# A change to a kernel

A Trainium2 kernel in raw Bass. Each change is traced through the code before it is run; then its result is given, and at the end why.

## The inputs

From the reference program:

~~~python
D_MODEL = 1024
BATCH = 1
SEQ = 128
DEPTH = 2
DEC_BATCH = 1
DEC_SEQ = 1024
PAST_LEN = 256
GRID_W = 64
N_EVEN = (DEPTH + 1) // 2
N_ODD = DEPTH // 2
MOD_CHUNKS = 6
EPS = 1e-6
CONV_DIM = D_MODEL // 2
CONV_W = 3
N_Q_HEADS = 8
N_KV_HEADS = 2
GQA_GROUP = N_Q_HEADS // N_KV_HEADS
HEAD_DIM = (D_MODEL // 2) // N_Q_HEADS
WINDOW = 128
ATTN_BLOCK = 128
ROPE_BASE = 10000.0
AB_IN = 3 * CONV_DIM + (N_Q_HEADS + 2 * N_KV_HEADS) * HEAD_DIM
AB_OUT = CONV_DIM + N_Q_HEADS * HEAD_DIM
GLA_HEADS = 4
GLA_DK = (D_MODEL // 2) // GLA_HEADS
GLA_DV = D_MODEL // GLA_HEADS
GLA_RANK = 16
GLA_GATE_NORM = 16.0
GLA_CHUNK = 64
GLA_IN = 2 * GLA_HEADS * GLA_DK + 2 * GLA_HEADS * GLA_DV + 2 * GLA_RANK
D_FF = 4 * D_MODEL
NEG_INF = -1e30
kernel_name = 'hybrid_diffusion_conv_swa_gla_step'
_drawn_inputs = setup_inputs
def setup_inputs(seed: int = 0) -> dict:
    key = jax.random.key(seed)
    ks = jax.random.split(key, 24)
    f32 = jnp.float32
    def nrm(k, shape, s):
        return jax.random.normal(k, shape, f32) * s
    return {
        'x_prompt': nrm(ks[0], (BATCH, SEQ, D_MODEL), 1.0),
        'x_sample': nrm(ks[1], (DEC_BATCH, DEC_SEQ, D_MODEL), 1.0),
        'cache_k': nrm(ks[2], (DEC_BATCH, N_EVEN, PAST_LEN, N_KV_HEADS, HEAD_DIM), 1.0),
        'cache_v': nrm(ks[3], (DEC_BATCH, N_EVEN, PAST_LEN, N_KV_HEADS, HEAD_DIM), 1.0),
        'state_fwd': nrm(ks[4], (DEC_BATCH, N_ODD, GLA_HEADS, GLA_DK, GLA_DV), 0.5),
        'state_bwd': nrm(ks[5], (DEC_BATCH, N_ODD, GLA_HEADS, GLA_DK, GLA_DV), 0.5),
        'c': nrm(ks[6], (DEC_BATCH, D_MODEL), 1.0),
        'c_ctx': nrm(ks[7], (D_MODEL,), 1.0),
        'mod_w': nrm(ks[8], (DEPTH, D_MODEL, MOD_CHUNKS * D_MODEL), D_MODEL ** -0.5),
        'mod_b': nrm(ks[9], (DEPTH, MOD_CHUNKS * D_MODEL), 0.02),
        'norm_g': 1.0 + nrm(ks[10], (DEPTH, 4, D_MODEL), 0.05),
        'ab_w_in': nrm(ks[11], (N_EVEN, D_MODEL, AB_IN), D_MODEL ** -0.5),
        'conv_w': nrm(ks[12], (N_EVEN, CONV_W, CONV_DIM), CONV_W ** -0.5),
        'attn_sink': nrm(ks[13], (N_EVEN, N_Q_HEADS), 1.0),
        'ab_w_out': nrm(ks[14], (N_EVEN, AB_OUT, D_MODEL), AB_OUT ** -0.5),
        'gla_w_in': nrm(ks[15], (N_ODD, D_MODEL, GLA_IN), D_MODEL ** -0.5),
        'gla_gate_w': nrm(ks[16], (N_ODD, 2, GLA_RANK, GLA_HEADS * GLA_DK), GLA_RANK ** -0.5),
        'gla_gate_b': nrm(ks[17], (N_ODD, 2, GLA_HEADS * GLA_DK), 0.1),
        'gla_norm_g': 1.0 + nrm(ks[18], (N_ODD, GLA_DV), 0.05),
        'gla_w_out': nrm(ks[19], (N_ODD, GLA_HEADS * GLA_DV, D_MODEL), (GLA_HEADS * GLA_DV) ** -0.5),
        'mlp_w1': nrm(ks[20], (DEPTH, D_MODEL, D_FF), D_MODEL ** -0.5),
        'mlp_w2': nrm(ks[21], (DEPTH, D_FF, D_MODEL), D_FF ** -0.5),
    }
def setup_inputs(seed=0):
    import zlib
    import numpy as np
    out = dict(_drawn_inputs(seed))
    spreads = {}
    factors = {'cache_k': 3.552,
     'cache_v': 3.131,
     'state_fwd': 25.86,
     'state_bwd': 29.274,
     'attn_sink': 8.0,
     'gla_norm_g': 8.595}
    for name, (base, spread) in spreads.items():
        noise = np.random.default_rng([zlib.crc32(name.encode()), seed]).standard_normal(out[name].shape)
        drawn = base * np.exp(spread * noise) if base else spread * noise
        out[name] = __import__('jax').numpy.asarray(drawn.astype(out[name].dtype))
    for name, factor in factors.items():
        out[name] = (out[name] * factor).astype(out[name].dtype)
    return out
~~~

## The kernel

This version passes the check below. Parts that the changes do not touch are left out, as marked.

~~~python
from contextlib import ExitStack, contextmanager
import numpy as np
import concourse.bass as bass
from concourse import mybir
ALU = mybir.AluOpType
ACT = mybir.ActivationFunctionType
F32 = mybir.dt.float32
F32R = mybir.dt.float32r
U8 = mybir.dt.uint8
AX_X = mybir.AxisListType.X
P = 128
D = 1024
DC = D // P
TILES = 9
# ... lines 15 to 17 left out
GN = GT * P
# ... lines 19 to 23 left out
HD = 64
# ... lines 25 to 28 left out
GH = 4
DV = 256
# ... lines 31 to 34 left out
LEVELS = [64, 32, 16, 8, 4, 2, 1]
# ... lines 36 to 46 left out
    def last(self, sem, lag=0):
# ... lines 48 to 51 left out
    def next(self, sem, n=1):
# ... lines 53 to 58 left out
        before = dict(self.n)
# ... lines 60 to 67 left out
def build(nc, io):
    base = 16512
    Q = TILES * D * 4
    RA, RB, RC, RD = (base + i * Q for i in range(4))
    RW = base + 4 * Q
    PANEL = D * 4
    RS = RW + 3 * SLOTS * PANEL
# ... lines 75 to 112 left out
    gq = at("gq", [P, TILES, GH, P], F32, RD)
    gk = at("gk", [P, TILES, GH, P], F32, RD + Q // 2)
    gv = at("gv", [P, TILES, D], F32, RB)
    bc_f = at("bc_f", [P, TILES, GH, P], F32, RA)
    bc_b = at("bc_b", [P, TILES, GH, P], F32, RC)
# ... lines 118 to 146 left out
    st = [at(f"st{i}", [P, GH, DV], F32, w + 4096 * i) for i in range(2)]
    gap = [at(f"gap{i}", [P, 4, GH * P // 2], F32, o) for i, o in enumerate((w + 8192, w + 12288, w + 36864)[:3])]
    xx = [[at(f"xx{i}{x}", [P, GH, P], F32, w + 16384 + 4096 * i + 2048 * x) for x in range(2)] for i in range(2)]
    og = [at(f"og{i}", [P, D], F32, o) for i, o in enumerate((w + 45056, RS))]
    qh = at("qh", [P, GH, P], F32, w + 24576)
    kh = at("kh", [P, GH, P], F32, w + 26624)
    khn = [at(f"khn{i}", [P, GH, P], F32, w + 28672 + 2048 * i) for i in range(2)]
    att = [at(f"att{i}", [P, GH, P], F32, w + 32768 + 2048 * i) for i in range(2)]
# ... lines 155 to 161 left out
    gw = [at(f"gw{i}", [3 * ZR, GH * P], F32, o) for i, o in enumerate((w + 41984, RK + 3104))]
    gw_r = [at(f"gw_r{i}", [3 * ZR, GH * P], F32R, o) for i, o in enumerate((w + 41984, RK + 3104))]
    gw_h = [at(f"gw_h{i}", [3 * ZR, GH * P], F32R, w + 37376 + 2048 * i) for i in range(2)]
    masks = at("masks", [P, len(LEVELS), P], F32, RS)
    tot_b = at("tot_b", [P, TILES, GH], F32, RS + 8704)
    dec = at("dec", [P, 2 * TILES, GH], F32, RS + 8864)
    rs4 = at("rs4", [P, TILES, 2, GH], F32, RK + 6304)
# ... lines 169 to 184 left out
    og_d = io["og_scratch"]
    with ExitStack() as ctx:
        ps = ctx.enter_context(nc.psum_tensor("ps", [P, 8, 512], F32))
        psf = ps[:, :, :].rearrange("p b n -> p (b n)")
        def sem(name):
            return ctx.enter_context(nc.semaphore(name))
# ... lines 191 to 258 left out
        y_last = sem("y_last")
        og_out = [sem(f"og_out{i}") for i in range(2)]
        sp_gate = sem("sp_gate")
        og_in = [sem(f"og_in{i}") for i in range(2)]
        gla_in = sem("gla_in")
        mask_in = sem("mask_in")
        gz_done = [sem(f"gz_done{i}") for i in range(2)]
        gz_read = [sem(f"gz_read{i}") for i in range(2)]
        r_hi = sem("r_hi")
        gw_hi = sem("gw_hi")
        gw_lo = sem("gw_lo")
        g_ln = sem("g_ln")
        g_neg = sem("g_neg")
        g_sum = sem("g_sum")
        d_ready = sem("d_ready")
        e_ready = sem("e_ready")
        xt_ready = sem("xt_ready")
        gram_ready = sem("gram_ready")
        gram_taken = sem("gram_taken")
        diag_ready = sem("diag_ready")
        khn_t = sem("khn_t")
        khn_ready = sem("khn_ready")
        ob_ready = sem("ob_ready")
        ob_taken = sem("ob_taken")
        upd_ready = sem("upd_ready")
        st_ready = sem("st_ready")
        st_in = sem("st_in")
        st_out = sem("st_out")
        o_ready = sem("o_ready")
        o_sum = sem("o_sum")
        o_sq = sem("o_sq")
        o_rcp = sem("o_rcp")
        o_gate = sem("o_gate")
        o_nrm = sem("o_nrm")
        ot_ready = sem("ot_ready")
        gm_hi = sem("gm_hi")
        gm_lo = sem("gm_lo")
        dec_ready = sem("dec_ready")
        gla_free = sem("gla_free")
        block = ctx.enter_context(nc.Block())
        N_CONST = 6
        O_BANK, TURN_BANK, ROWS_BANK, ROPE_BANK, KC_BANK = 3, 3, 2, 7, 5
        ROUNDS = 2 * KINDS - 2
        LATE = ROUNDS * DC
        IN_PANELS = 2 + 4 + 3 * CC
        UNITS = IN_PANELS * GROUPS
        CONV_UNIT = 6 * GROUPS
        PAIRS = 4 * TILES
        FIRST_USED = DC
        TURN_RING = (5, 6, 7, 3)
        RING = len(TURN_RING)
        TURN_MODS, COND_BANK = 4, 4
        PIECES = 2 * GROUPS
        MIXED = [(g, part) for g in range(GROUPS) for part in (1, 0)]
        MIX_CHUNKS = tuple(range(CC, DC)) + tuple(range(CC))
# ... lines 314 to 319 stand in the diff
            return [0] if b == 0 else [x for x in (b - 1, b, b + 1) if 1 <= x < TILES]
        def pair_of_unit(u):
            return u - CONV_UNIT if u >= CONV_UNIT else None
        def pair_width(p):
            b = p // 4
            return (len(own_tiles(b)) + (2 if b else 0)) * P
        def s_bank(u):
            return psf[:, (4 + 2 * u) * 512:(6 + 2 * u) * 512]
        def weights(p):
            return (prob_0, prT_0) if p < 4 else (prob, prT)
        def wide(x):
            return x[:, :, :].rearrange("p t n -> p (t n)")
        mod_unit = [u for u in range(2, CONV_UNIT) for _ in range(2)]
        for s in range(UNITS - CONV_UNIT):
            late_burst = s // 3 % 3 == 2
            last = s >= UNITS - CONV_UNIT - 3
            mod_unit += [CONV_UNIT + s] * ((2, 2, 0) if last else (0, 2, 2) if late_burst else (2, 1, 1))[s % 3]
        assert len(mod_unit) == LATE
        def mods_after(u):
            return [k for k in range(LATE) if mod_unit[k] == u]
        def rows_after(u):
            return [q for q in range(ROUNDS) if mod_unit[DC * q + DC - 1] + 1 == u]
        def rope_after(u):
# ... lines 343 to 353 left out
        def acc(t):
            return psf[:, 0:2 * 512] if t == GT else psf[:, (2 + 2 * t) * 512:(4 + 2 * t) * 512]
# ... lines 356 to 369 left out
        def z_step(q, step):
            i, s = divmod(q - step - Z_FIRST, 4)
            return i if s == 0 and 0 <= i < 2 * GH else None
# ... lines 373 to 383 left out
        def _(sp):
            T = Tally()
            sp.dma_start(rows3[0:DC, :], io["c_ctx"].rearrange("(r n) -> r n", n=P)).then_inc(cond_in, 16)
            sp.dma_start(rows3[DC:2 * DC, :], io["c"].rearrange("b (r n) -> (b r) n", n=P)).then_inc(cond_in, 16)
            sp.dma_start(ident[:], io["c_ident"]).then_inc(cond_in, 16)
            sp.sem_inc(pan_used, SLOTS - 1)
            fed = [0]
            def feed(pieces, slot=None):
# ... lines 392 to 394 left out
                sp.wait_ge(pan_used, T.next(pan_used))
                sp.sem_inc(sp_gate, 1)
                for lo, up, c0, c1, src in pieces:
                    dst = p_raw[s][lo:up, c0:c1] if c1 == DC else p_raw[s][lo:up, :, c0:c1]
                    sp.dma_start(dst, src).then_inc(pan_in[s], 16)
# ... lines 400 to 423 left out
            def late_mod(k):
                if k >= MODS:
                    sp.wait_ge(modp_used, FIRST_USED + k - MODS + 1)
# ... lines 427 to 429 left out
                sp.dma_start(mod_p[k % MODS][:], src).then_inc(modp_landed[k % MODS], 16)
            def first_mod(b):
                sp.dma_start(mod_w[b][:], io["mod_w"][0][P * b:P * (b + 1), 0:2 * D]).then_inc(mod_landed[b], 16)
            def first_x(n):
                if n == 0:
                    sp.dma_start(x_in[:, 0, :], io["x_prompt"][0]).then_inc(first_in[0], 16)
                    sp.dma_start(x_in[:, 1:3, :], io["x_sample"][0, 0:2 * P].rearrange("(t p) d -> p t d", p=P)).then_inc(
                        first_in[0], 16)
                else:
                    sp.dma_start(x_in[:, 3 * n:3 * n + 3, :], io["x_sample"][0, GN * n - P:GN * (n + 1) - P].rearrange(
# ... lines 440 to 453 left out
            for dst, src in ((cosT[:], io["c_cos"]), (sinT[:], io["c_sin"]), (rot[:], io["c_rot"])):
                sp.dma_start(dst, src).then_inc(rope_in, 16)
            for dst, src in ((kc_n[:], io["cache_k"][0, 0].rearrange("(t p) h d -> p t (h d)", p=P)),
                             (v_c[:], io["cache_v"][0, 0].rearrange("(t p) h d -> p t (h d)", p=P)),
                             (band[:, 0, :], io["c_band"][:, 0, :]), (band[:, 2, :], io["c_band"][:, 1, :])):
                sp.dma_start(dst, src).then_inc(att_in, 16)
# ... lines 460 to 467 left out
            sp.wait_ge(modp_used, FIRST_USED + LATE)
            sp.sem_inc(pan_used, 1)
            feed(out_rows(0, out_chunk(0, 3)))
            def load_x(layer, n):
                if layer == 0:
                    if n == 0:
                        sp.dma_start(xt[0][:, 0, :], io["x_prompt"][0]).then_inc(x_loaded[0], 16)
                        sp.dma_start(xt[0][:, 1:3, :], io["x_sample"][0, 0:2 * P].rearrange("(t p) d -> p t d", p=P)).then_inc(
                            x_loaded[0], 16)
                    else:
                        sp.dma_start(xt[0][:, 3 * n:3 * n + 3, :], io["x_sample"][0, GN * n - P:GN * (n + 1) - P].rearrange(
                            "(t p) d -> p t d", p=P)).then_inc(x_loaded[n], 16)
                else:
                    sp.dma_start(xt[1][:, 3 * n:3 * n + 3, :], x_d[3 * n:3 * n + 3].rearrange("t p d -> p t d")).then_inc(
                        x_loaded[n], 16)
            def out_panels(layer, first):
                for p in range(first, OP_PANELS):
                    feed(out_rows(layer, out_chunk(layer, p)))
                    if p in (5, 9, 13):
                        if p == 5 and layer == 0:
                            sp.wait_ge(mix_lo, PIECES)
                        load_x(layer, (p - 5) // 4)
            def mlp_panels(layer):
# ... lines 491 to 493 left out
                    feed([(0, P, 0, DC, w1[f])])
                def down(f):
                    feed([(0, P, 0, DC, w2[f])])
                for g in range(GROUPS):
                    n = UNROLLED[layer][g]
                    for f in range(n):
                        up(f)
                        if g or f:
                            down((f - 1) % NF)
                    with T.loop(sp, (NF - n) // 2, [(pan_used, 4)]) as i:
                        for f in range(2):
                            up(i * 2 + (n + f))
                            down(i * 2 + (n + f - 1))
                down(NF - 1)
            out_panels(0, 4)
            mlp_panels(0)
            gla = io["gla_w_in"][0]
            feed([(0, P, ZR * j, ZR * (j + 1), gla[:, GLA_IN - ZR:].rearrange("(k p) n -> p k n", p=P)) for j in range(3)])
            for f in range(8):
                feed([(0, P, 0, DC, columns(gla[:, 0:3 * D], f))])
            for q in range(2 * OP_PANELS):
                c, part = q % DC, 1 if value_panels(q) else 2
                feed([(0, P, 0, DC, gla[P * c:P * (c + 1), part * D:(part + 1) * D].rearrange("p (c n) -> p c n", n=P))])
            sp.wait_ge(g_sum, 2 * GH)
# ... lines 518 to 523 stand in the diff
            sp.wait_ge(upd_ready, updates_done(2 * (TILES - 1)))
            feed(out_rows(1, 2))
            sp.wait_ge(o_ready, 2 * (TILES - 1))
            sp.wait_ge(st_out, 32)
            out_panels(1, 3)
            mlp_panels(1)
            for t in range(6, TILES):
# ... lines 531 to 538 stand in the diff
            out = []
            for a, tile in enumerate(TURNS):
                for level in range(NL):
                    if LEVELS[level] > 1:
                        out.append(("S", tile, level))
                    out.append(("M", tile, level))
                    if level == 1 and a:
                        out += closing(TURNS[a - 1])
                    if level == 2 and tile != 1:
                        out.append(("k1", tile, 0))
                if tile:
                    out.append(("q1", tile, 0))
            return out + closing(TURNS[-1])
        factor_at = {x: i for i, x in enumerate(factor_order())}
        FACTORS = len(factor_at)
        def gap_order():
            out = []
            for kind, tile, level in factor_order():
                if kind == "M":
                    out.append(("g", tile, level))
                elif kind in ("k0", "q1"):
                    out.append((kind, tile, 0))
            return out
        gap_at = {x: i for i, x in enumerate(gap_order())}
        def gap_user(kind, tile, level):
            return factor_at[("M" if kind == "g" else kind, tile, level)]
# ... lines 565 to 568 left out
        def halves(t, level):
            return t.rearrange("p h (b s n) -> p (h b) s n", s=2, n=LEVELS[level])
        E_BANK = (2, 7)
        def factor(m):
            return ps[:, E_BANK[m % 2], :].rearrange("p (h n) -> p h n", h=GH)
        def by_parity(m, s):
            return m[:, :, :].rearrange("p (m s) n -> p m s n", s=2)[:, :, s, :]
        def turned_o(s):
            return psf[:, 0:2 * 512].rearrange("p (m s n) -> p m s n", s=2, n=P)[:, :, s, :]
        def pool_gla(pool):
            pool.wait_ge(g_sum, 2 * GH)
            pool.wait_ge(pan_used, SLOTS + FEEDS_TO_GLA - 2)
            gaps = gap_order()
            for r, (kind, tile, level) in enumerate(gaps):
# ... lines 583 to 585 left out
                if kind in ("k0", "q1"):
                    b = bc_b if kind == "q1" else bc_f
                    ref = tot_b[:, tile].unsqueeze(2) if kind == "q1" else b[:, tile, :, P - 1:P]
                    nc.gpsimd.tensor_tensor(plain(out), b[:, tile], ref.broadcast_to([P, GH, P]), ALU.subtract).then_inc(d_ready, 1)
                    continue
                n = LEVELS[level]
# ... lines 592 to 602 left out
        def _(pool):
# ... lines 604 to 610 left out
            for tile in range(TILES):
                if tile:
                    pool.wait_ge(o_sum, tile)
                pool.wait_ge(og_in[tile % 2], 16 * (tile // 2 + 1))
                if tile >= 2:
                    pool.wait_ge(ot_ready, tile - 1)
                nc.gpsimd.tensor_tensor(oo[tile % 2][:], o_b[tile][:], og[tile % 2][:], ALU.mult).then_inc(o_gate, 1)
                pool.wait_ge(o_gate, tile + 1)
                pool.wait_ge(o_rcp, tile + 1)
                x = oo[tile % 2][:].rearrange("p (h v) -> p h v", h=GH)
                nc.gpsimd.tensor_tensor(x, x, rs4[:, tile, 1, :].unsqueeze(2).broadcast_to([P, GH, DV]), ALU.mult).then_inc(o_nrm, 1)
# ... lines 622 to 632 left out
        def _(act):
# ... lines 634 to 679 left out
            def unit_take(u):
                p, n = divmod(u, GROUPS)
                b = u % UNIT_BANKS
                cols = slice(GN * n, GN * (n + 1))
                src = ps[:, b, 0:GN]
                act.wait_ge(unit_done[b], u // UNIT_BANKS + 1)
                if p < 6:
                    dst = k_t[:, cols] if p == 0 else v_t[:, cols] if p == 1 else q_t[:, p - 2, cols]
# ... lines 688 to 705 left out
                nc.scalar.activation(c_cv[:, cols], src, ACT.Copy).then_inc(unit_read[b], 1)
# ... lines 707 to 744 left out
            def mixed_hi(i):
                g, part = MIXED[i]
                cols = slice(GN * g, GN * (g + 1))
                if part == 0:
                    act.wait_ge(conv_m, GROUPS * (CC - 1) + g + 1)
                    act.wait_ge(cache_out, 32)
                    nc.scalar.activation(conv_hi[:, :, cols], conv_f[:, :, cols], ACT.Copy).then_inc(mix_hi, 1)
                else:
                    if g:
                        act.wait_ge(ao_taken, PAIRS)
                    nc.scalar.activation(at_hi[g][:], q_t[:, :, cols], ACT.Copy).then_inc(mix_hi, 1)
# ... lines 756 to 907 left out
            def qk_take(p, n):
# ... lines 909 to 914 left out
                else:
                    dst, scale = (gq, P ** -0.5) if p < 5 else (gk, 1.0)
# ... lines 917 to 947 left out
            def og_take(g):
                for t in range(GT):
# ... lines 950 to 952 left out
                    if i >= 2:
                        act.wait_ge(og_out[i % 2], 16 * (i // 2))
                    nc.scalar.activation(og_s[i % 2][:], acc(t), ACT.Silu).then_inc(acc_read[t], 1)
                    act.wait_ge(acc_read[t], T.next(acc_read[t]))
                    act.dma_start(og_d[3 * g + t], og_s[i % 2][:]).then_inc(og_out[i % 2], 16)
# ... lines 958 to 999 left out
            def decays():
                act.wait_ge(g_sum, 2 * GH)
                nc.scalar.activation(dec[:, 0:TILES, :], bc_f[:, :, :, P - 1], ACT.Exp, scale=1 / GATE_NORM)
                nc.scalar.activation(dec[:, TILES:2 * TILES, :], tot_b[:], ACT.Exp, scale=1 / GATE_NORM).then_inc(dec_ready, 1)
            def exp_factor(kind, tile, level=0):
# ... lines 1005 to 1017 left out
                else:
                    r = gap_at[("g", tile, level)]
                    act.wait_ge(d_ready, r + 1)
                    n = LEVELS[level]
# ... lines 1022 to 1026 left out
            def turn_take_k(bank):
                n = turns[0]
                turns[0] += 1
                act.wait_ge(khn_t, n + 1)
                if n >= 2:
                    act.wait_ge(upd_ready, updates_done(n - 1))
                nc.scalar.activation(khn[n % 2][:].rearrange("p h n -> p (h n)"), ps[:, bank, :], ACT.Copy).then_inc(khn_ready, 1)
            def o_take(a):
                act.wait_ge(ob_ready, a + 1)
                nc.scalar.activation(o_b[TURNS[a]][:], psf[:, 3 * 512:5 * 512], ACT.Copy).then_inc(ob_taken, 1)
            for a, tile in enumerate(TURNS):
                for level in range(NL):
                    if LEVELS[level] > 1:
                        exp_factor("S", tile, level)
                    exp_factor("M", tile, level)
                    if level == 0:
                        if a >= 2:
                            act.wait_ge(ob_ready, a - 1)
                        act.wait_ge(gram_ready, 8 * a + 1)
                        nc.scalar.activation(att[a % 2][:].rearrange("p h n -> p (h n)"), ps[:, 0, :], ACT.Copy,
                                             scale=2.0).then_inc(diag_ready, 1)
                    if level == 0 and a:
                        turn_take_k(3)
                    if level == 1 and a:
                        for x in closing(TURNS[a - 1]):
                            exp_factor(*x)
                    if level == 2 and tile != 1:
                        exp_factor("k1", tile)
                    if level == 3 and a == 0:
                        decays()
                    if level == 2 and a == 2:
                        act.wait_ge(st_ready, 1)
                        act.dma_start(io["new_state_bwd"][0, 0].rearrange("h k v -> k h v"), st[0][:]).then_inc(st_out, 16)
                    if level == 6 and a:
                        o_take(a - 1)
                if tile:
# ... lines 1063 to 1072 stand in the diff
                act.dma_start(og[tile % 2][:], og_d[tile]).then_inc(og_in[tile % 2], 16)
            def head_norm(tile):
                if tile:
                    act.wait_ge(o_sum, tile)
                for h in range(GH):
                    last = nc.scalar.activation(junk_n[:, h * DV:(h + 1) * DV], o_b[tile][:, h * DV:(h + 1) * DV], ACT.Square,
                                                accum_out=rs4[:, tile, 0, h:h + 1])
                own(last)
                nc.scalar.activation(rs4[:, tile, 1, :], rs4[:, tile, 0, :], ACT.Sqrt, bias=eps[:, 0:1],
                                     scale=1.0 / DV).then_inc(o_sq, 1)
            def gated_hi(tile):
                act.wait_ge(ot_ready, tile + 1)
# ... lines 1085 to 1096 stand in the diff
                head_norm(tile)
                if tile + 2 < TILES - 1:
                    turn_take_k((2, 7)[tile % 2])
                if tile and tile + 1 < TILES:
# ... lines 1101 to 1108 stand in the diff
            for t in range(GT):
                post_square(1, 1, 2, t)
            act.wait_ge(cache_out, 32)
            act.wait_ge(st_out, 32)
        @block.vector
        def _(dve):
            T = Tally()
            V = nc.vector
            def own(ins):
                ins.then_inc(dve_own, 1)
                dve.wait_ge(dve_own, T.next(dve_own))
            V.memset(ones[:], 1.0).then_inc(dve_set, 1)
            V.memset(eps[:], EPS).then_inc(dve_set, 1)
            V.memset(csil[:], 0.0).then_inc(dve_set, 1)
            dve.sem_inc(sq_ready, 2)
            T.add(sq_ready, 2)
            def split_lo(s, width=P):
                dve.wait_ge(pan_hi, T.next(pan_hi))
                V.tensor_tensor(p_lo[s][:, :, 0:width], p_raw[s][:, :, 0:width], p_hi[s][:, :, 0:width].bitcast(F32),
                                ALU.subtract).then_inc(pan_lo, 1)
            def first_scale(g):
                for t in range(GT):
                    i = GT * g + t
# ... lines 1132 to 1177 left out
            def rope(r):
                x, cols = rope_piece(r)
# ... lines 1180 to 1182 left out
                V.tensor_tensor(rt2[:], ps[:, ROPE_BANK, :], sinT[:, cols], ALU.mult).then_inc(rope_read, 1)
                own(V.tensor_tensor(x, x, cosT[:, cols], ALU.mult))
# ... lines 1185 to 1187 left out
            def conv(u):
                i, part, n = (u - CONV_UNIT) // 9, (u - CONV_UNIT) // 3 % 3, u % GROUPS
                cols = slice(GN * n, GN * (n + 1))
# ... lines 1191 to 1205 left out
                if part == 2:
# ... lines 1207 to 1210 left out
                    else:
                        V.tensor_tensor(conv_f[:, i, cols], y_cv[:, GN * n + 2:GN * (n + 1) + 2], c_cv[:, cols],
                                        ALU.mult).then_inc(conv_m, 1)
            def maxima(p):
# ... lines 1215 to 1217 left out
                for u in range(2):
                    last = None
                    for i, tile in enumerate(own_tiles(b)):
                        if b and tile != b:
                            cols = s_bank(u)[:, (i + 2) * P:(i + 3) * P]
                            last = V.tensor_tensor(cols, cols, band[:, tile - b + 1, :], ALU.add)
# ... lines 1224 to 1237 left out
            def mixed_lo(i):
                g, part = MIXED[i]
                cols = slice(GN * g, GN * (g + 1))
                dve.wait_ge(mix_hi, i + 1)
                if part == 0:
                    V.tensor_tensor(conv_lo[:, :, cols], conv_f[:, :, cols], conv_hi[:, :, cols].bitcast(F32),
                                    ALU.subtract).then_inc(mix_lo, 1)
                else:
                    V.tensor_tensor(at_lo[g][:], q_t[:, :, cols], at_hi[g][:].bitcast(F32), ALU.subtract).then_inc(mix_lo, 1)
# ... lines 1247 to 1375 left out
            def r_lo(n):
                b = (0, 1, 8)[n] % PARTS
                cols = slice(GN * n, GN * (n + 1))
                dve.wait_ge(r_hi, n + 1)
                V.tensor_tensor(r_t[ZR:2 * ZR, cols], ps[ZR:2 * ZR, b, 0:GN], r_t[ZR:2 * ZR, cols].bitcast(F32),
# ... lines 1381 to 1404 left out
            def z_scan(i, tiles):
                d, h = i // GH, i % GH
# ... lines 1407 to 1440 left out
            dve.wait_ge(g_sum, 2 * GH)
            dve.wait_ge(acc_done[GT - 1], ACC_AFTER_GLA_IN)
            def scale(kind, tile, level=0):
                m = factor_at[(kind, tile, level)]
                a = TURNS.index(tile)
                dve.wait_ge(e_ready, m + 1)
                if kind in ("S", "M"):
                    if kind == "S" or LEVELS[level] == 1:
# ... lines 1449 to 1451 left out
                    out, x = xx[level % 2][0 if kind == "S" else 1][:], (gk if kind == "S" else gq)[:, tile]
# ... lines 1453 to 1456 left out
                elif kind == "q1":
                    if a > 1:
                        dve.wait_ge(ob_ready, a)
                    out, x = qh[:], gq[:, tile]
                else:
                    dve.wait_ge(gram_ready, 8 * (a + 1))
                    out = x = (gk if kind == "k0" else gq)[:, tile]
                V.tensor_tensor(out, x, factor(m), ALU.mult).then_inc(xt_ready, 1)
            def place(a, level):
# ... lines 1466 to 1469 left out
                else:
                    dve.wait_ge(gram_taken, NL * a + level)
                V.copy_predicated(att[a % 2][:], masks[:, level, :].bitcast(mybir.dt.int32).unsqueeze(1).broadcast_to([P, GH, P]),
                                  ps[:, (8 * a + 1 + level) % 2, :].rearrange("p (h n) -> p h n", h=GH)).then_inc(gram_taken, 1)
            steps_done = [0]
            def state_step(d, tile):
                dve.wait_ge(upd_ready, steps_done[0] + 1)
                if tile == 0:
                    V.tensor_copy(st[0][:].rearrange("p h v -> p (h v)"), psf[:, 5 * 512:7 * 512]).then_inc(st_ready, 1)
                else:
                    for h in range(GH):
                        last = V.scalar_tensor_tensor(out=st[1][:, h, :], in0=st[1][:, h, :],
                                                      scalar=dec[:, TILES * d + tile, h:h + 1],
                                                      in1=psf[:, 5 * 512 + DV * h:5 * 512 + DV * (h + 1)],
# ... lines 1484 to 1487 left out
            for a, tile in enumerate(TURNS):
                for level in range(NL):
                    if LEVELS[level] > 1:
                        scale("S", tile, level)
                    scale("M", tile, level)
                    if level:
                        place(a, level - 1)
                    elif a:
                        place(a - 1, NL - 1)
                    if level == 1 and a:
                        for x in closing(TURNS[a - 1]):
                            scale(*x)
                    if level == 2 and tile != 1:
                        scale("k1", tile)
                if a:
                    dve.wait_ge(ob_ready, a)
                    if a == 1:
                        dve.wait_ge(dec_ready, 1)
                    if a == 2:
                        dve.wait_ge(st_in, 16)
                    state_step(1, TURNS[a - 1])
                if tile:
                    scale("q1", tile)
            place(TILES - 1, NL - 1)
            for x in closing(TURNS[-1]):
                scale(*x)
            def root_inverse(tile):
                dve.wait_ge(o_sq, tile + 1)
                V.reciprocal(rs4[:, tile, 1, :], rs4[:, tile, 1, :]).then_inc(o_rcp, 1)
            def forward_step(tile, pair):
                n = 2 * tile + pair
                dve.wait_ge(upd_ready, TILES - 1 + n + 1)
                if tile:
                    dve.wait_ge(o_ready, n - 1)
# ... lines 1522 to 1534 stand in the diff
            def gated_lo(tile):
                dve.wait_ge(gm_hi, tile + 1)
                for s in range(2):
                    last = V.scalar_tensor_tensor(out=by_parity(m_lo[tile], s), in0=turned_o(s), scalar=vec2[:, 72 + s:73 + s],
                                                  in1=by_parity(m_hi[tile], s).bitcast(F32), op0=ALU.mult, op1=ALU.subtract)
                last.then_inc(gm_lo, 1)
            dve.wait_ge(ob_taken, TILES)
            dve.wait_ge(st_out, 16)
            for tile in range(TILES):
                if tile >= 3:
                    gated_lo(tile - 3)
                if tile == 1:
                    dve.wait_ge(st_in, 32)
                if tile < TILES - 1:
                    forward_step(tile, 0)
                if tile:
                    dve.wait_ge(o_ready, 2 * tile)
                    V.tensor_tensor(o_b[tile][:], psf[:, 3 * 512:5 * 512], o_b[tile][:], ALU.add).then_inc(o_sum, 1)
# ... lines 1553 to 1559 stand in the diff
            out_stage(1)
            mlp(1)
            for t in range(GT):
                post_add(1, 1, 2, t)
        @block.tensor
        def _(pe):
            T = Tally()
            M = nc.tensor
            def turn(out, in_):
                n = in_.shape[0]
                return M.transpose(out, in_, ident[0:n, 0:n])
            pe.wait_ge(cond_in, 48)
            turn(ps[:, COND_BANK, 0:2 * DC], rows3[:]).then_inc(cond_turned, 1)
            rings = [0]
            def first_turn(g, c):
                b = TURN_RING[rings[0] % RING]
                if rings[0] >= RING:
                    pe.wait_ge(tr_read, rings[0] - RING + 1)
                rings[0] += 1
                if c == 0:
                    pe.wait_ge(xn_ready, T.next(xn_ready, GT))
                for t in range(GT):
                    last = turn(ps[:, b, t * P:(t + 1) * P], x_in[:, GT * g + t, c * P:(c + 1) * P])
                last.then_inc(tr_done, 1)
# ... lines 1584 to 1588 left out
            def unit(u, between=None):
# ... lines 1590 to 1595 left out
                for c in range(DC):
                    if p == 0:
                        pe.wait_ge(h_ready, DC * n + c + 1)
                    for w, x in ((p_hi, 0), (p_hi, 1), (p_lo, 0)):
                        mm = M.matmul(ps[:, b, 0:GN], w[s][:, c, :], h0[n][x][:, c, :],
# ... lines 1601 to 1608 left out
            def late_mod(k):
# ... lines 1610 to 1613 left out
                for j in range(4):
                    last = M.matmul(ps[32 * j:32 * j + MOD_ROWS, ROWS_BANK, 0:256], csil[:, b, :],
# ... lines 1616 to 1628 left out
            def scores(p):
# ... lines 1630 to 1642 left out
                for c0, first, m in runs:
                    for u in range(2):
                        rows = slice(HD * u, HD * (u + 1))
                        keys = kc_t[rows, :] if first is None else k_t[rows, first * P:(first + m) * P]
                        last = M.matmul(s_bank(u)[:, c0:c0 + m * P], q_t[rows, j, b * P:(b + 1) * P], keys, start=True,
# ... lines 1648 to 1657 left out
            def output(p):
# ... lines 1659 to 1665 left out
                for i, (what, x) in enumerate(values):
                    for u in range(2):
                        cols = slice(HD * u, HD * (u + 1))
                        v = v_c[:, x, cols] if what == "ctx" else v_n[:, x, cols]
                        last = M.matmul(ps[cols, O_BANK, 2 * P:3 * P], v, weights(p)[1][u][:, i, :], start=(i == 0),
# ... lines 1671 to 1678 left out
            for b in range(DC):
# ... lines 1680 to 1688 left out
                for j in range(4):
                    last = M.matmul(ps[32 * j:32 * j + MOD_ROWS, ROWS_BANK, :], csil[:, b, :],
# ... lines 1691 to 1698 left out
            for u in range(UNITS):
# ... lines 1700 to 1728 left out
                if r is not None:
# ... lines 1730 to 1737 left out
                    M.matmul(ps[:, ROPE_BANK, :], rot[:], rope_piece(r)[0], start=True, stop=True).then_inc(rope_mm, 1)
# ... lines 1739 to 1751 left out
            def rows_panel(s, lhs, begin, end, slots=(0, 1, 2), order=(0, 1, 2), before=None):
                for t in order:
# ... lines 1754 to 1761 left out
                    for x, w, edge in ((x_hi, p_hi, 0), (x_hi, p_lo, 1), (x_lo, p_hi, 2)):
                        for half in range(2):
                            cols = slice(512 * half, 512 * (half + 1))
                            mm = M.matmul(acc(slot)[:, cols], x, flat(w[s])[:, cols], start=begin and edge == 0,
# ... lines 1766 to 1823 left out
            def up(layer, g, i):
# ... lines 1825 to 1830 left out
                for c in range(DC):
                    for w, x in ((p_hi, hi), (p_hi, lo), (p_lo, hi)):
                        mm = M.matmul(ps[:, b, 0:GN], w[s][:, c, :], x[:, c, :], start=(c == 0 and x is hi and w is p_hi),
# ... lines 1834 to 1842 left out
            def mlp(layer):
                for g in range(GROUPS):
# ... lines 1845 to 1863 left out
                    for b in list(banks):
# ... lines 1865 to 1873 left out
            def part(s, g, width=P):
# ... lines 1875 to 1878 left out
                for c in range(DC):
                    for w, x in ((p_hi, 0), (p_hi, 1), (p_lo, 0)):
                        mm = M.matmul(ps[0:width, b, 0:GN], w[s][:, c, 0:width], hx[g][x][:, c, :],
# ... lines 1882 to 1912 left out
            def z_project(i, parts):
                d, h = i // GH, i % GH
                for n in parts:
# ... lines 1916 to 1919 left out
                    M.matmul(ps[:, b, 0:GN], gw_r[d][:, h * P:(h + 1) * P], r_t[:, GN * n:GN * (n + 1)],
# ... lines 1921 to 1933 left out
            def turn_k(x, bank):
                turns[0] += 1
                for h in range(GH):
                    last = turn(ps[:, bank, h * P:(h + 1) * P], x[:, h, :])
                last.then_inc(khn_t, 1)
            def update(n, tile):
# ... lines 1940 to 1942 left out
                for h in range(GH):
                    last = M.matmul(psf[:, 5 * 512 + DV * h:5 * 512 + DV * (h + 1)], khn[n % 2][:, h, :],
                                    gv[:, tile, DV * h:DV * (h + 1)], start=True, stop=True)
                last.then_inc(upd_ready, 1)
            def forward_update(tile, pair):
# ... lines 1948 to 1951 left out
                for h in range(2 * pair, 2 * pair + 2):
                    last = M.matmul(psf[:, 5 * 512 + DV * h:5 * 512 + DV * (h + 1)], khn[n % 2][:, h, :],
                                    gv[:, tile, DV * h:DV * (h + 1)], start=True, stop=True)
                last.then_inc(upd_ready, 1)
            def gram(a, i, stationary, moving):
                if i < 2 and a:
                    pe.wait_ge(gram_taken, NL * a - 1 + i)
                elif i == 2:
                    pe.wait_ge(diag_ready, a + 1)
                elif i > 2:
                    pe.wait_ge(gram_taken, NL * a + i - 2)
                for h in range(GH):
                    last = M.matmul(ps[:, i % 2, h * P:(h + 1) * P], stationary[:, h, :], moving[:, h, :], start=True, stop=True)
                last.then_inc(gram_ready, 1)
            def att_out(a, h0, h1):
                tile = TURNS[a]
                if h0 == 0:
                    pe.wait_ge(gram_taken, NL * (a + 1))
                    if a:
                        pe.wait_ge(ob_taken, a)
                        pe.wait_ge(xt_ready, factor_at[("q1", tile, 0)] + 1)
                    pe.wait_ge(khn_ready, min(a + 1, TILES - 1))
                    if a == 1:
                        pe.wait_ge(st_in, 16)
                    if a >= 2:
                        pe.wait_ge(st_ready, a)
                for h in range(h0, h1):
                    o = psf[:, 3 * 512 + DV * h:3 * 512 + DV * (h + 1)]
                    last = M.matmul(o, att[a % 2][:, h, :], gv[:, tile, DV * h:DV * (h + 1)], start=True, stop=(tile == 0))
                    if tile:
                        last = M.matmul(o, qh[:, h, :], st[1][:, h, :], start=False, stop=True)
                if h1 == GH:
                    last.then_inc(ob_ready, 1)
            for a, tile in enumerate(TURNS):
                gram(a, 0, gk[:, tile], gq[:, tile])
                for level in range(NL):
                    pe.wait_ge(xt_ready, factor_at[("M", tile, level)] + 1)
                    x = xx[level % 2]
                    gram(a, 1 + level, x[0] if LEVELS[level] > 1 else gk[:, tile], x[1])
                    if level == 1 and a:
                        update(a - 1, TURNS[a - 1])
                    if 2 <= level < 6 and a:
                        att_out(a - 1, level - 2, level - 1)
                    if level == 6 and tile != 1:
                        pe.wait_ge(xt_ready, factor_at[("k1", tile, 0)] + 1)
                        if a:
                            pe.wait_ge(ob_taken, a)
                        else:
# ... lines 2000 to 2006 stand in the diff
                    pe.wait_ge(xt_ready, FACTORS)
                if tile >= 2:
                    pe.wait_ge(khn_ready, TILES - 1 + tile - 1)
                turn_k(gk[:, tile], (2, 7)[tile % 2])
            def from_state(tile, pair):
                pe.wait_ge(xt_ready, factor_at[("q0", tile, 0)] + 1)
                if tile == 1:
                    pe.wait_ge(ob_taken, TILES)
                    pe.wait_ge(st_in, 32)
                else:
# ... lines 2017 to 2023 stand in the diff
                pe.wait_ge(o_nrm, tile + 1)
                if tile:
                    pe.wait_ge(gm_lo, tile)
                else:
                    pe.wait_ge(gram_taken, NL * TILES)
# ... lines 2029 to 2036 stand in the diff
                        from_state(tile, pair)
                    if tile < TILES - 1:
                        forward_update(tile, pair)
                if tile + 2 < TILES - 1:
                    turn_k0(tile + 2)
                if tile >= 2:
                    turn_o(tile - 2)
            pe.wait_ge(st_ready, TILES - 1 + 2 * (TILES - 1))
            pe.wait_ge(o_sum, TILES - 1)
            out_stage(1, lambda x, tile, c: (m_hi, m_lo)[x][tile][:, c, :])
            mlp(1)
def tables():
    f32 = np.float32
    quarter = HD // 4
    inv = (f32(10000.0) ** (-(np.arange(quarter, dtype=f32) * f32(2.0) / f32(2 * quarter)))).astype(f32)
    pos = np.arange(LAT)
    f = np.arange(P) % HD
    where = np.where((f < HD // 2)[:, None], (pos // 64)[None, :], (pos % 64)[None, :]).astype(f32)
    ang = (where * inv[f % quarter][:, None]).astype(f32)
    rot = np.zeros((P, P), f32)
    for m in range(P):
        if m % (2 * quarter) < quarter:
            rot[m + quarter, m] = -1.0
# ... lines 2060 to 2063 left out
    masks = np.zeros((P, len(LEVELS), P), f32)
    for i, n in enumerate(LEVELS):
# ... lines 2066 to 2069 left out
_INS = ["x_prompt", "x_sample", "cache_k", "cache_v", "state_fwd", "state_bwd", "c", "c_ctx", "mod_w", "mod_b", "norm_g",
        "ab_w_in", "conv_w", "attn_sink", "ab_w_out", "gla_w_in", "gla_gate_w", "gla_gate_b", "gla_norm_g", "gla_w_out",
        "mlp_w1", "mlp_w2"]
_OUTS = [("y_prompt", (1, P, D)), ("y_sample", (1, LAT, D)), ("new_cache_k", (1, 1, P, 2, HD)),
         ("new_cache_v", (1, 1, P, 2, HD)), ("new_state_fwd", (1, 1, GH, P, DV)), ("new_state_bwd", (1, 1, GH, P, DV))]
def kernel(**inputs):
# ... lines 2076 to 2080 left out
    io = {name: nc.dram_tensor(name, a.shape, mybir.dt.from_np(a.dtype), kind="ExternalInput").ap()
          for name, a in arrays.items()}
    for name, shape in _OUTS:
        io[name] = nc.dram_tensor(name, shape, F32, kind="ExternalOutput").ap()
    for name in ("x_scratch", "og_scratch"):
        io[name] = nc.dram_tensor(name, (TILES, P, D), F32, kind="Internal").ap()
# ... lines 2087 to 2089 left out
~~~

## The check

Each version is built for the chip and then run in the instruction-level simulator with its race detector on. The run must end, and the outputs must be finite and agree with the reference within bounds. A version can fail by a data race, a semaphore race, a deadlock, NaN or inf, wrong values, a read of memory that it has not written, or a refusal by the build. The simulator fills memory that was never written with NaN and refuses most reads of bytes that still belong to an earlier tile. The race detector takes semaphore waits and drains, with what follows from them, as order. Queue order serves between TensorE's matmuls and transposes, except in the row-tile case below; on another engine it does not order a compute instruction's write after an earlier compute instruction's read, whatever the distance. It also counts as data races, when nothing orders them, two engines on one PSUM bank and 32-partition quadrant, reads included; two matmuls from different row tiles of one tiling mode into one bank and quadrant; and two Pool instructions in which different Q7 cores both read or both write the same 16 partitions, the cores being counted from each operand's start partition. A wait on an engine's compute instruction covers its earlier compute instructions. Most reads of SBUF or PSUM bytes last written under another tensor's name are refused, padding included.

## Change 1, to the kernel above

~~~diff
--- before.py
+++ after.py
@@ -314,6 +314,8 @@
         OUT_SLOTS = ((0, 1, 2), (3, 0, 1), (2, 0, 1))
         OUT_ORDER = ((0, 1, 2), (1, 2, 0), (1, 2, 0))
         OUT_USES = [sum(s.count(i) for s in OUT_SLOTS) for i in range(GT + 1)]
+        TURNS = [0] + list(range(TILES - 1, 0, -1))
+        NL = len(LEVELS)
         def updates_done(n):
             return n if n < TILES else TILES - 1 + 2 * (n - TILES + 1)
         def own_tiles(b):
@@ -518,6 +520,13 @@
             sp.dma_start(masks[:], io["c_masks"]).then_inc(mask_in, 16)
             sp.wait_ge(acc_done[GT - 1], ACC_AFTER_GLA_IN)
             sp.dma_start(st[1][:], io["state_bwd"][0, 0].rearrange("h k v -> k h v")).then_inc(st_in, 16)
+            sp.wait_ge(st_out, 16)
+            sp.dma_start(st[0][:], io["state_fwd"][0, 0].rearrange("h k v -> k h v")).then_inc(st_in, 16)
+            for i in range(2):
+                sp.wait_ge(og_out[i], 16 * ((TILES + 1 - i) // 2))
+            sp.dma_start(og[0][:], og_d[0]).then_inc(og_in[0], 16)
+            sp.wait_ge(gram_taken, NL * TILES)
+            sp.dma_start(og[1][:], og_d[1]).then_inc(og_in[1], 16)
             sp.wait_ge(gla_free, 1)
             feed(out_rows(1, 0))
             feed(out_rows(1, 1))
@@ -531,8 +540,6 @@
                 sp.wait_ge(x_new, 27 + t + 1)
                 sp.dma_start(io["y_sample"][0, P * (t - 1):P * t], xt[1][:, t, :]).then_inc(y_last, 16)
             sp.wait_ge(y_last, 48)
-        TURNS = [0] + list(range(TILES - 1, 0, -1))
-        NL = len(LEVELS)
         def closing(tile):
             return ([("k0", tile, 0)] if tile < TILES - 1 else []) + ([("q0", tile, 0)] if tile else [])
         def factor_order():
@@ -1063,10 +1070,11 @@
                     exp_factor("q1", tile)
             for x in closing(TURNS[-1]):
                 exp_factor(*x)
-            o_take(TILES - 1)
             act.wait_ge(xt_ready, FACTORS)
             act.sem_inc(gla_free, 1)
-            act.dma_start(st[1][:], io["state_fwd"][0, 0].rearrange("h k v -> k h v")).then_inc(st_in, 16)
+            turn_take_k(2)
+            turn_take_k(7)
+            o_take(TILES - 1)
             def load_og(tile):
                 if tile >= 2:
                     act.wait_ge(o_gate, tile - 1)
@@ -1085,12 +1093,6 @@
                 for s in range(2):
                     last = nc.scalar.activation(by_parity(m_hi[tile], s), turned_o(s), ACT.Copy, scale=vec2[:, 72 + s:73 + s])
                 last.then_inc(gm_hi, 1)
-            for i in range(2):
-                act.wait_ge(og_out[i], 16 * ((TILES + 1 - i) // 2))
-            load_og(0)
-            load_og(1)
-            turn_take_k(2)
-            turn_take_k(7)
             for tile in range(TILES):
                 if tile >= 2:
                     gated_hi(tile - 2)
@@ -1101,8 +1103,8 @@
                     load_og(tile + 1)
                 if tile == 1:
                     act.wait_ge(st_ready, TILES - 1 + 2)
-                    act.dma_start(io["new_state_fwd"][0, 0].rearrange("h k v -> k h v"), st[0][:]).then_inc(st_out, 16)
-                if tile >= TILES - 2:
+                    act.dma_start(io["new_state_fwd"][0, 0].rearrange("h k v -> k h v"), st[1][:]).then_inc(st_out, 16)
+                if tile < 2:
                     panel_hi()
             out_stage(1)
             mlp(1)
@@ -1522,13 +1524,13 @@
                 heads = range(2 * pair, 2 * pair + 2)
                 if tile == 0:
                     cols = slice(2 * DV * pair, 2 * DV * (pair + 1))
-                    V.tensor_copy(st[0][:].rearrange("p h v -> p (h v)")[:, cols],
+                    V.tensor_copy(st[1][:].rearrange("p h v -> p (h v)")[:, cols],
                                   psf[:, 5 * 512 + 2 * DV * pair:5 * 512 + 2 * DV * (pair + 1)]).then_inc(st_ready, 1)
                     return
                 if tile > 1:
                     dve.wait_ge(st_ready, TILES - 1 + n - 1)
                 for h in heads:
-                    last = V.scalar_tensor_tensor(out=st[1][:, h, :], in0=st[1][:, h, :], scalar=dec[:, tile, h:h + 1],
+                    last = V.scalar_tensor_tensor(out=st[0][:, h, :], in0=st[0][:, h, :], scalar=dec[:, tile, h:h + 1],
                                                   in1=psf[:, 5 * 512 + DV * h:5 * 512 + DV * (h + 1)],
                                                   op0=ALU.mult, op1=ALU.add)
                 last.then_inc(st_ready, 1)
@@ -1553,7 +1555,7 @@
                     root_inverse(tile - 1)
                 if tile < TILES - 1:
                     forward_step(tile, 1)
-                if tile >= TILES - 2:
+                if 1 <= tile <= 2:
                     panel_lo()
             gated_lo(TILES - 3)
             root_inverse(TILES - 1)
@@ -2000,7 +2002,6 @@
                             for t in range(GT):
                                 pe.wait_ge(acc_read[t], acc_uses[t])
                         turn_k(kh, 3)
-            att_out(TILES - 1, 0, GH)
             def turn_k0(tile):
                 pe.wait_ge(xt_ready, factor_at[("k0", tile, 0)] + 1)
                 if tile == 0:
@@ -2017,7 +2018,7 @@
                     pe.wait_ge(o_sum, tile - 1)
                     pe.wait_ge(st_ready, TILES - 1 + 2 * (tile - 1) + pair + 1)
                 for h in range(2 * pair, 2 * pair + 2):
-                    last = M.matmul(psf[:, 3 * 512 + DV * h:3 * 512 + DV * (h + 1)], gq[:, tile, h, :], st[1][:, h, :],
+                    last = M.matmul(psf[:, 3 * 512 + DV * h:3 * 512 + DV * (h + 1)], gq[:, tile, h, :], st[0][:, h, :],
                                     start=True, stop=True)
                 last.then_inc(o_ready, 1)
             def turn_o(tile):
@@ -2029,8 +2030,10 @@
                 for c in range(DC):
                     last = turn(psf[:, c * P:(c + 1) * P], oo[tile % 2][:, c * P:(c + 1) * P])
                 last.then_inc(ot_ready, 1)
+            att_out(TILES - 1, 0, 2)
             turn_k0(0)
             turn_k0(1)
+            att_out(TILES - 1, 2, GH)
             for tile in range(TILES):
                 for pair in range(2):
                     if tile:
~~~

### Trace

1. The hunks in order.
 - `TURNS` and `NL` are defined earlier, because SP now uses `NL`.
 - SP gains waits on `st_out`, `og_out` and `gram_taken`, the load of `state_fwd` into `st[0]` (`st_in`), and the loads of `og[0]` and `og[1]` (`og_in`), all before `gla_free`.
 - The old definitions of `TURNS` and `NL` go.
 - ACT drops its `st_in` DMA, releases `gla_free` before `o_take(TILES - 1)`, and takes the two K turns (banks 2 and 7) before that `o_take`.
 - ACT drops the `og_out` waits, `load_og(0)`, `load_og(1)` and the old K takes.
 - `new_state_fwd` is read from `st[1]`; `panel_hi` moves to tiles 0 and 1.
 - DVE writes the prompt's state to `st[1]` and runs the forward recurrence in `st[0]`.
 - `panel_lo` moves to tiles 1 and 2.
 - PE's `att_out(TILES - 1, ...)` is split around two `turn_k0` calls; `from_state` reads `st[0]`.

2. Names. `TURNS = [0] + list(range(8, 0, -1))` gives 0, 8, 7, ..., 1, and `NL` is 7. The `_(sp)` body reads `NL` at `sp.wait_ge(gram_taken, NL * TILES)`, value 63. The definition now stands above it, so the name exists.

3. Can the new SP waits deadlock? `st_out` reaches 16 from ACT's DMA at a = 2, which needs `st_ready` 1, given by DVE at a = 1. The `og_out` DMAs are issued in `og_take`, before the turns. `gram_taken` reaches 63 when DVE does `place(TILES - 1, NL - 1)`; none of the printed DVE waits before it depends on an SP instruction behind the new ones. `gla_free` follows from `xt_ready` at `FACTORS`. No cycle appears.

4. PE and ACT at the end of the turns. PE issues heads 0 and 1 of `att_out(8)`, then `turn_k0(0)`, `turn_k0(1)`, then heads 2 and 3, which give `ob_ready` 9. ACT takes turns n = 8 and n = 9. These need `upd_ready` at `updates_done(7)` = 7 and `updates_done(8)` = 8. The eight backward updates come from a = 0 to 7, issued earlier. ACT then does `o_take(8)`. The turns write banks 2 and 7, `att_out` banks 3 and 4. The `khn_ready` wait in `att_out(8)` is `min(9, 8)` = 8, met by the takes inside the turns. This order closes.

5. `st[1]` under the forward path. The last readers of its backward contents are the `qh` matmuls of `att_out(8)`. DVE executes `dve.wait_ge(ob_taken, TILES)` before its copy into `st[1]`, and `ob_taken` 9 follows `ob_ready` 9. The output DMA waits for `TILES - 1 + 2` = 10, both halves of tile 0's copy. Tiles 1 and up write only `st[0]`. The swap of values is consistent.

6. `st[0]`. DVE's copy at a = 1 gives `st_ready` 1, ACT's DMA reads it, and SP waits for `st_out` 16 before overwriting it. `from_state(1)` and DVE's tile 1 both wait for `st_in` 32. The data accesses to `st[0]` are ordered.

7. Could SP's wait for `st_out` 16 be met ambiguously by the second `st_out` DMA? ACT reaches that DMA after `head_norm(1)`, which waits for `o_sum` 1. DVE gives `o_sum` 1 after its wait for `st_in` 32, and 32 needs the `state_fwd` DMA that SP issues after this very wait. The second DMA is therefore behind the SP wait.

8. `og`. `og[1]` at `RS` spans 4096 bytes over `masks` (7 * 128 * 4 = 3584). The masks are read by `copy_predicated`, counted in `gram_taken`, and 63 covers all of them. `og[0]` spans w+45056 to w+49152, clear of `gw[0]`, which ends at w+44032. Its later refill waits for `o_gate` 1, behind Pool's own wait on `og_in[0]` 16. That semaphore has one DMA in flight at a time.

9. The same question for `st_in`: is there only one DMA in flight? SP issues the load of `st[1]` from `state_bwd` with `.then_inc(st_in, 16)`. The next SP instruction is `sp.wait_ge(st_out, 16)`, then the load of `st[0]` with another `.then_inc(st_in, 16)`. SP never waits for `st_in`. The old second load sat on ACT behind `xt_ready` at `FACTORS`.
 The waits at 16 are two. PE's is in `att_out(1, 0, 1)`, called in the loop's a = 2 at level 2, after `gram(2, 3)`. DVE's is at a = 2 after all seven levels, before `state_step(1, TURNS[1])`.

10. Does `st_out` 16 imply that either wait was passed? ACT issues its DMA in a = 2 at level 2, after `act.wait_ge(st_ready, 1)`. `st_ready` 1 comes from `state_step(1, 0)` in DVE's a = 1, where only `dec_ready` is waited for, no `st_in`. ACT's other printed waits by then are `ob_ready` 1 (from `att_out(0)`, which skips the `a == 1` wait) and `gram_ready` 17 (from `gram(2, 0)`). PE reaches its `st_in` wait only at level 2, after those.
 The wait lines of `exp_factor` are partly left out, but two E banks need only earlier factors consumed, and the printed DVE wait on `st_in` is at the end of a = 2. No printed line puts a wait for `st_in` ahead of ACT's DMA.

11. The consequence by count. Both loads go out on SP. The Trainium skill's page "DMA: Bandwidth & Descriptors" says that completion is not FIFO per issuing engine, that engines post their +1 separately, and that two DMAs in flight on one semaphore can meet a wait before the first has landed. Here 10 increments of the `state_bwd` load and 6 of the `state_fwd` load make 16, and PE may read a partly landed `st[1]`. The waits at 16 are unordered with the second load's increments, whatever the usual timing.

12. Panels. `gla_free` no longer implies `att_out(8)` finished reading `att[0]` and `qh`, and `panel_hi` and `panel_lo` run six tiles earlier. Which slabs these slots cover is left out, so whether they meet `qh`, `att` or `khn` cannot be settled. Both panel splits still run twice before `out_stage(1)`.

13. Weighing. The value flow of the swapped states is sound, no deadlock appears, and the `og` moves are covered. The fault shown by printed lines is the shared `st_in`: waits at 16 with two DMAs that nothing orders. It holds on every schedule as a missing order and arises early, at a = 2. An overlay race with the early panels is only possible. The forecast is a semaphore race.

Verdict before the run: it fails with a semaphore race (chance of passing: 14 in 100).

### Result

The version failed with a semaphore race.

~~~text
SemaphoreRace: SP (I-1253) increments semaphore 236:st_in from 16 to 32 and is not ordered after PE (I-18421)'s wait for it >= 16, which can be met by SP (I-1251) (incremented it to 16) and also by this update: on hardware the wait may pass after either.
~~~

## Trying a fix

Steps 9 to 11 found it: I-1251 is the `state_bwd` load, I-1253 the `state_fwd` load, I-18421 PE's wait at 16; DVE's wait at 16 shares the fault. The second load must follow the first's full count, so SP itself should wait for `st_in` 16.

~~~diff
--- before.py
+++ after.py
@@ -522,4 +522,5 @@
             sp.dma_start(st[1][:], io["state_bwd"][0, 0].rearrange("h k v -> k h v")).then_inc(st_in, 16)
             sp.wait_ge(st_out, 16)
+            sp.wait_ge(st_in, 16)
             sp.dma_start(st[0][:], io["state_fwd"][0, 0].rearrange("h k v -> k h v")).then_inc(st_in, 16)
             for i in range(2):
~~~

SP issues the second load only after all 16 increments of the first, so no increment of it can help to meet PE's or DVE's wait at 16. The new wait cannot deadlock: it needs only SP's own earlier DMA. The remaining risk is a fault hidden behind this one, above all the early `panel_hi` and `panel_lo`, whose slabs may meet `qh`, `khn` or `att`. That keeps the chance moderate. Chance of passing: 66 in 100.

The patched version passed the check.

The pass confirms that the missing order on `st_in` was the only fault this check found; the version was not run on a chip. The patch cures it: the `state_fwd` load now follows every increment that a wait for 16 counts. It gives up the overlap of the two loads on SP, and also holds back SP's later instructions. The full count is not the only remedy: ordering that load after PE's and DVE's waits for 16 would also serve, and so would a second semaphore for it, with both waits for 32 replaced by waits for 16 on that semaphore.

## Why change 1 failed

A wait for a count tolerates an increment that it did not count where that increment is ordered after the wait or after the increments counted; in change 1 neither holds for the `state_fwd` load's increments and PE's wait for 16. Before the change the first held: the forward load stood on ACT behind `o_take(TILES - 1)` and `xt_ready` at `FACTORS`, which follow PE's and DVE's waits. A chip could be harmed too: a mixed sum can pass before `st[1]` has landed.

The trace in hindsight. The verdict before the run was right. Steps 9 and 10 decided it, with step 11 giving the consequence. Step 12 is false where it says that `panel_hi` and `panel_lo` "run six tiles earlier": `panel_hi` moved from tiles 7 and 8 to 0 and 1, seven earlier, and `panel_lo`, from 7 and 8 to 1 and 2, moved six.

Step 10 rested partly on left-out lines of `exp_factor`; the message settles that they do not order PE's wait before the second load. The message names PE's wait alone; that DVE's wait shares the fault, as the try says, is read from the code and rests partly on the same left-out lines. Its lists of printed waits are also incomplete: ACT waits for `khn_t` 1 and 2 in `turn_take_k` as well, and DVE waits for `ob_ready` 1 and `upd_ready` 1, not only `dec_ready`, before it gives `st_ready` 1. PE gives these added counts before its `st_in` wait, so the conclusion stands.

Step 3 relied on the unprinted call sites of `og_take`. Step 12 left open an overlay race of the early panels with `qh`, `att` or `khn`, and the forecast of the try kept that doubt. The patched version keeps those panel moves and the early `gla_free`, so under this check the doubt does not materialise.

To carry over. When a DMA that shares a semaphore with an earlier DMA moves to another queue or earlier in the program, check that its issue is ordered after every wait for the earlier count, or after the earlier DMA's full count. A wait on some other buffer's store does not by itself supply that order.
